# A change to a kernel

A Trainium2 kernel in raw Bass. Each change is traced through the code before it is run; then its result is given, and at the end why.

## The inputs

From the reference program:

~~~python
D_MODEL = 1024
BATCH = 1
SEQ = 1024
DEPTH = 1
ATTN_HEADS = 8
ATTN_KV_HEADS = 2
ATTN_HEAD_DIM = 64
WINDOW = 128
ATTN_BLOCK = 128
NUM_BUCKETS = 32
MAX_DISTANCE = 128
GLA_HEADS = 4
GLA_DK = 64
GLA_DV = 128
GLA_GATE_RANK = 16
GLA_GATE_NORM = 16.0
GLA_CHUNK = 64
D_FF = 4 * D_MODEL
EPS = 1e-6
N_MOD = 6
ATTN_Q = ATTN_HEADS * ATTN_HEAD_DIM
ATTN_KV = ATTN_KV_HEADS * ATTN_HEAD_DIM
GLA_K = GLA_HEADS * GLA_DK
GLA_V = GLA_HEADS * GLA_DV
SPLIT_SIZES = (ATTN_Q, ATTN_KV, ATTN_KV, GLA_K, GLA_K, GLA_V, GLA_V, GLA_GATE_RANK)
SPLIT_POINTS = tuple(int(s) for s in np.cumsum(SPLIT_SIZES)[:-1])
D_IN = int(sum(SPLIT_SIZES))
D_MIX = ATTN_Q + GLA_V
kernel_name = "hybrid_swa_gla_adaln_layer"
_drawn_inputs = setup_inputs
def setup_inputs(seed: int = 0) -> dict:
    key = jax.random.key(seed)
    ks = jax.random.split(key, 14)
    nrm = jax.random.normal
    f32 = jnp.float32
    return {
        "x": nrm(ks[0], (BATCH, SEQ, D_MODEL), f32),
        "c": nrm(ks[1], (BATCH, D_MODEL), f32),
        "w_ada": nrm(ks[2], (DEPTH, D_MODEL, N_MOD * D_MODEL), f32) * (0.5 * D_MODEL ** -0.5),
        "b_ada": nrm(ks[3], (DEPTH, N_MOD * D_MODEL), f32) * 0.01,
        "w_in": nrm(ks[4], (DEPTH, D_MODEL, D_IN), f32) * D_MODEL ** -0.5,
        "w_gate_up": nrm(ks[5], (DEPTH, GLA_GATE_RANK, GLA_K), f32) * GLA_GATE_RANK ** -0.5,
        "b_gate": nrm(ks[6], (DEPTH, GLA_K), f32) * 0.1,
        "gla_norm_g": 1.0 + 0.01 * nrm(ks[7], (DEPTH, GLA_DV), f32),
        "attn_sinks": nrm(ks[8], (DEPTH, ATTN_HEADS), f32) * 0.5,
        "rel_bias": nrm(ks[9], (NUM_BUCKETS, ATTN_HEADS), f32) * 0.5,
        "w_out": nrm(ks[10], (DEPTH, D_MIX, D_MODEL), f32) * D_MIX ** -0.5,
        "w_mlp_in": nrm(ks[11], (DEPTH, D_MODEL, D_FF), f32) * D_MODEL ** -0.5,
        "w_mlp_out": nrm(ks[12], (DEPTH, D_FF, D_MODEL), f32) * D_FF ** -0.5,
        "final_norm_g": 1.0 + 0.01 * nrm(ks[13], (D_MODEL,), f32),
    }
def setup_inputs(seed=0):
    import zlib
    import numpy as np
    out = dict(_drawn_inputs(seed))
    spreads = {}
    factors = {'b_ada': 3.586,
     'b_gate': 7.848,
     'gla_norm_g': 8.0,
     'attn_sinks': 8.0,
     'rel_bias': 3.143,
     'final_norm_g': 5.525}
    for name, (base, spread) in spreads.items():
        noise = np.random.default_rng([zlib.crc32(name.encode()), seed]).standard_normal(out[name].shape)
        drawn = base * np.exp(spread * noise) if base else spread * noise
        out[name] = __import__('jax').numpy.asarray(drawn.astype(out[name].dtype))
    for name, factor in factors.items():
        out[name] = (out[name] * factor).astype(out[name].dtype)
    return out
~~~

## The kernel

This version passes the check below. Parts that the changes do not touch are left out, as marked.

~~~python
import numpy as np
import concourse.bass as bass
from concourse import mybir
from concourse.alu_op_type import AluOpType as ALU
F32 = mybir.dt.float32
F32R = mybir.dt.float32r
I32 = mybir.dt.int32
ACT = mybir.ActivationFunctionType
AX = mybir.AxisListType
ds = bass.ds
P = 128
D = 1024
T = 1024
KT = D // P
NT = T // P
HALF = 512
HEADS = 8
DH = 64
BUCKETS = 32
MAX_DISTANCE = 128
GLA_HEADS = 4
DK = 64
DV = 128
CHUNK = 64
# ... lines 25 to 31 left out
Q0, K0, V0, QG0, KG0, VG0, GO0, Z0 = 0, 512, 640, 768, 1024, 1280, 1792, 2304
# ... lines 33 to 36 left out
SLOT_F, SLOT_T, SLOT_O, SLOT_M = 0, 5, 9, 13
# ... lines 38 to 65 left out
class Chain:
    def __init__(self, eng, sem):
        self.eng, self.sem, self.count, self.turn, self.per_turn = eng, sem, 0, None, 0
    def link(self, instruction):
        instruction.then_inc(self.sem, 1)
        self.count += 1
        if self.turn is None:
            self.eng.wait_ge(self.sem, self.count)
        else:
            self.eng.wait_ge(self.sem, self.turn * self.per_turn + self.count)
# ... lines 76 to 81 left out
def build(nc, x, c, w_ada, b_ada, w_in, w_gate_up, b_gate, gla_norm_g, attn_sinks, rel_bias,
# ... lines 83 to 86 left out
    w_in_d = w_in[0].rearrange("(k p) n -> p k n", p=P)
# ... lines 88 to 90 left out
    bias_rows = nc.dram_tensor("bias_rows", [HEADS, 384], F32, kind="Internal")
# ... lines 92 to 99 left out
    q_t = at(64, "q_t", [4, T])
    k_t = at(80, "k_t", [P + T])
    v_tok = at(84.5, "v_tok", [NT + 1, P])
    gq_t = at(89, "gq_t", [2, T])
# ... lines 104 to 106 left out
    bias_rev = at(113, "bias_rev", [HEADS, 2 * P])
# ... lines 108 to 115 left out
    prob = at(134, "prob", [HEADS, 2 * P])
# ... lines 117 to 120 left out
    bias = at(146, "bias", [HEADS, 2 * P])
# ... lines 122 to 127 left out
    a_mask = at(154, "a_mask", [GLA_HEADS, P])
    state_a = at(156, "state_a", [2, DV])
    state_b = at(157, "state_b", [2, DV])
# ... lines 131 to 136 left out
    gate1 = at(210, "gate1", [D])
# ... lines 138 to 149 left out
    b_gate_c = vec(2)
    b_col = vec(6 * KT)
    n_sink = vec(HEADS)
    rel_ext = vec(HEADS)
    decay, cum_last = vec(2 * NCH), vec(2 * NCH)
    ssq, var, lnv, rstd, newt = vec(NT), vec(NT), vec(NT), vec(NT), vec(NT)
    mx, nm, sd, es, rs, den = (vec(HEADS) for _ in range(6))
    gss, gvar, gln, grs, gnt = (vec(GLA_HEADS) for _ in range(5))
    decay3 = decay.rearrange("p (t c) -> p t c", t=2)
    cum_last3 = cum_last.rearrange("p (t c) -> p t c", t=2)
    bank = [nc.alloc_psum_tensor(f"bank{i}", [P, 512], F32) for i in range(8)]
    def sem(name):
        return nc.alloc_semaphore(name)
# ... lines 163 to 168 stand in the diff
    s_ada_b = sem("ada_b_landed")
    s_z_raw = sem("z_raw_landed")
    s_raw = [sem("raw_landed0"), sem("raw_landed1")]
    s_c_exp, s_ada_used, s_ada_sum, s_ada_full, s_gate_full, s_gate_copied, s_ada_col = (
        sem(n) for n in ("c_exp", "ada_used", "ada_summed", "ada_full", "gate_full", "gate_copied", "ada_col"))
    s_gated, s_hi, s_lo = (sem(n) for n in ("raw_gated", "slot_hi", "slot_lo"))
    s_full, s_free = sem("psum_full"), sem("psum_free")
    s_sq, s_var, s_root, s_nrm = (sem(n) for n in ("squares", "variance", "root", "normed"))
    s_set = sem("memsets")
    s_bias_full, s_bias_read = sem("bias_turned"), sem("bias_read")
    s_rows_full, s_rows, s_rows_out, s_bias = (
        sem(n) for n in ("bias_rows_full", "bias_rows_copied", "bias_rows_written", "bias_landed"))
    s_act = sem("act_stage")
    s_zhi, s_zlo = sem("z_hi_done"), sem("z_lo_done")
    s_gate_v, s_gate_s = sem("gates_by_vector"), sem("gates_by_scalar")
    s_g_copy, s_sg_sum, s_sigmoid = sem("g_out_copied"), sem("silu_summed"), sem("sigmoid_ready")
    s_sg_e, s_sg, s_sg_full = sem("silu_exp"), sem("silu_ready"), sem("g_out_full")
    s_sc_full, s_sc_free, s_nm, s_exp, s_pn = (
        sem(n) for n in ("scores_full", "scores_read", "neg_max", "exps", "probs_ready"))
    s_pt_full, s_pt_a, s_pt_v = sem("probs_t_full"), sem("probs_t_by_scalar"), sem("probs_t_by_vector")
    s_oa_full, s_oa_hi, s_oa_lo = sem("attn_out_full"), sem("attn_out_hi"), sem("attn_out_lo")
    s_at_full, s_at = sem("gla_a_full"), sem("gla_a_masked")
    s_ks_full, s_ks = sem("gla_ks_full"), sem("gla_ks_copied")
    s_ds_full, s_st_b, s_st_a = sem("gla_ds_full"), sem("state_b_ready"), sem("state_a_ready")
    s_go_full, s_gsq, s_gvar, s_grt, s_og = (
        sem(n) for n in ("gla_o_full", "gla_squares", "gla_variance", "gla_root", "gla_out_ready"))
    s_gt_full, s_gt_hi, s_gt_lo = sem("gla_out_t_full"), sem("gla_out_t_hi"), sem("gla_out_t_lo")
    s_x1 = [sem("x1_landed0"), sem("x1_landed1")]
    s_gfin = sem("final_gain_landed")
    s_d1, s_fin, s_out = sem("down_added"), sem("final_ready"), sem("out_written")
    s_vch, s_sch, s_pool = sem("vector_own"), sem("scalar_own"), sem("pool_own")
    s_gn, s_wg = sem("gla_gain_landed"), sem("w_gate_landed")
    gate_rows = {2: gate1, 5: gate2}
    b_rows = gate1[0:6 * KT, 0:P]
    onehot_sb = gate2[0:BUCKETS + 1, 0:384]
    rows_sb = gate2[0:HEADS, 512:512 + 384]
    gain_col = vec(1)
    LAND = 64
    block = nc.Block()
    with block:
        @block.sync
        def _(sp):
            sp.dma_start(c_in, c[0].rearrange("(p k) -> p k", k=KT)).then_inc(s_c, 16)
            def ada_first(part):
                for j in range(KT // 2):
                    sp.dma_start(ada_w_first[:, part * KT + 2 * j:part * KT + 2 * j + 2, :],
                                 w_ada_d[:, 2 * j:2 * j + 2, part * D:(part + 1) * D])\
                        .then_inc(s_ada_first[part * KT // 2 + j], 16)
            def fill(s, par, sources):
                if not isinstance(s, int) or s >= 2:
                    sp.wait_ge(s_lo, s - 1)
                for dst, src in sources(par):
                    sp.dma_start(dst, src).then_inc(s_raw[par], 16)
            def raw_k(par):
                return raw[:, par, :].rearrange("p (k c) -> p k c", k=KT)
            def q_columns(s):
# ... lines 225 to 249 stand in the diff
                    yield r[0:DH, 0:4, :], w_out_d[0:256, c0:c0 + 256].rearrange("(t p) n -> p t n", p=DH)
                    yield r[DH:P, 0:4, :], w_out_d[256:512, c0:c0 + 256].rearrange("(t p) n -> p t n", p=DH)
                    for j in range(2):
                        yield (r[:, 4 + 2 * j:6 + 2 * j, :],
                               w_out_d[512 + 256 * j:768 + 256 * j, c0:c0 + 256].rearrange("(t p) n -> p t n", p=P))
                return parts
            def down_rows(g, half):
                def parts(par):
                    for j in range(4):
# ... lines 259 to 265 stand in the diff
            shifted = bass.AP(tensor=bias_rows, offset=0, ap=[[1, P], [384, HEADS], [1, 2 * P]])
            sp.dma_start(bias_rev[:, :, :], shifted).then_inc(s_bias, 16)
            for s in range(4):
                fill(SLOT_T + s, (SLOT_T + s) % 2, columns(w_in_d, VG0 + 256 * s))
            fill(SLOT_O, SLOT_O % 2, out_rows(0))
            sp.wait_ge(s_oa_lo, NT)
            sp.wait_ge(s_gt_lo, NT)
            for h in range(2):
                for t in range(4 * h, 4 * h + 4):
                    sp.dma_start(x1[:, t, :], x_d[:, t, :]).then_inc(s_x1[h], 16)
                fill(SLOT_O + 1 + h, (SLOT_O + 1 + h) % 2, out_rows(256 * (1 + h)))
            fill(SLOT_O + 3, (SLOT_O + 3) % 2, out_rows(256 * 3))
            for half in range(2):
                fill(SLOT_M + half, (SLOT_M + half) % 2, columns(w_up_d, 256 * half))
            def pair(g):
                for half in range(2):
                    fill(SLOT_M + 2 + 4 * g + half, (SLOT_M + half) % 2,
                         columns(w_up_d, (g + 1) * GROUP + 256 * half))
                for half in range(2):
                    fill(SLOT_M + 4 + 4 * g + half, (SLOT_M + half) % 2, down_rows(g, half))
            with sp.Fori(0, NG - 1, 1) as g:
                pair(g)
            for half in range(2):
                fill(SLOT_LAST - 1 + half, (SLOT_M + half) % 2, down_rows(NG - 1, half))
            sp.wait_ge(s_lo, SLOT_O + 4)
            sp.dma_start(gate1[:, :], final_norm_g.rearrange("(a d) -> a d", a=1).broadcast_to([P, D]))\
                .then_inc(s_gfin, 16)
            for t in range(NT):
                sp.wait_ge(s_fin, t + 1)
                sp.dma_start(out_d[:, t, :], x1[:, t, :]).then_inc(s_out, 16)
            sp.wait_ge(s_out, 16 * NT)
        @block.gpsimd
        def _(pool):
            pool.memset(ones[:, :], 1.0).then_inc(s_set, 1)
            pool.wait_ge(s_set, 1)
            pool.memset(rel_ext[BUCKETS:BUCKETS + 1, :], LOWEST).then_inc(s_set, 1)
# ... lines 302 to 315 left out
                    pool.wait_ge(s_rows, 1)
                    pool.dma_start(bias_rows.ap(), rows_sb).then_inc(s_rows_out, 16)
            pool.wait_ge(s_ada_used, 6 * KT)
# ... lines 319 to 324 stand in the diff
                pool.wait_ge(s_pool, n + 1)
                pool.wait_ge(s_sg_e, n + 1)
                pool.tensor_tensor(silu_g[:, :], silu_g[:, :], g_low[:, :], ALU.add).then_inc(s_sg_sum, 1)
                pool.wait_ge(s_sigmoid, n + 1)
                pool.tensor_tensor(silu_g[:, :], g_copy[:, :], silu_g[:, :], ALU.mult).then_inc(s_sg, 1)
        @block.tensor
        def _(pe):
            def act(part):
                return act_lo if part else act_hi
            def wsl(part, par):
                return (w_lo if part else w_hi)[:, par, :]
            def stationary_half(par, half, g, turned=None):
                for m in range(2):
# ... lines 338 to 340 left out
                    for k in range(KT):
                        if turned is not None and m == 0:
                            pe.wait_ge(s_free, turned + k)
                        for a, b in ((0, 0), (0, 1), (1, 0)):
                            w = wsl(a, par)[:, k * 256 + m * P:k * 256 + m * P + P]
# ... lines 346 to 350 left out
            def stationary_weights(s, par, g):
                pe.wait_ge(s_lo, s + 1)
                for half in range(2):
                    stationary_half(par, half, g + 2 * half)
            def moving_weights(s, par, g, tiles, stat, kt, width, split_last=False):
                pe.wait_ge(s_lo, s + 1)
                for i, t in enumerate(tiles):
# ... lines 358 to 364 left out
                    for k in range(kt):
                        for a, b in ((0, 0), (0, 1), (1, 0)):
                            mm = pe.matmul(bank[i % 4][:, 0:width], stat(a, k, t),
                                           wsl(b, par)[:, k * width:(k + 1) * width],
# ... lines 369 to 373 left out
            def ada(part):
                acc = ada_acc[:, part % 2, :]
                if part in gate_rows:
# ... lines 377 to 379 left out
                    if part == 5:
                        pe.wait_ge(s_gate_copied, 1)
# ... lines 382 to 392 left out
            def turn_half(src, half, g, nrm):
                pe.wait_ge(s_nrm, nrm)
# ... lines 395 to 401 left out
            def turn_and_first_slot(src, norms, halves, first, s, par):
                for half in range(2):
# ... lines 404 to 406 left out
                    stationary_half(par, half, first[half], halves[half] + 1)
            pe.wait_ge(s_b_rows, 16)
            pe.wait_ge(s_ident, 16)
            pe.transpose(bank[5][:, 0:6 * KT], b_rows, ident[0:6 * KT, 0:6 * KT]).then_inc(s_b_full, 1)
# ... lines 411 to 417 stand in the diff
            for s in range(1, 5):
                stationary_weights(s, s % 2, G_F + 4 * s)
                ada(s + 1)
# ... lines 421 to 447 left out
            pe.wait_ge(s_gate_copied, 2)
# ... lines 449 to 457 left out
            def probs_turned(n, g):
                pe.wait_ge(s_pn, 2 * n + g + 1)
                for kb in range(2):
                    if g == 1:
                        pe.wait_ge((s_pt_a, s_pt_v)[kb], 2 * n + 1)
                    elif n > 0 and kb == 0:
                        pe.wait_ge(s_oa_lo, n)
                    elif kb == 1:
# ... lines 466 to 484 left out
            def front(n, g, first=False):
                for hp in (2 * g, 2 * g + 1):
                    if not first or hp >= 2:
                        pe.wait_ge(s_sc_free, 4 * n + hp - 1)
                    for j in range(2):
                        h = 2 * hp + j
                        t = h % 4
                        q = q_t[g * DH:(g + 1) * DH, t, tok(n)]
# ... lines 493 to 495 left out
                        else:
                            mm = pe.matmul(bank[hp % 2][:, j * 256:j * 256 + 256], q,
                                           k_t[g * DH:(g + 1) * DH, n * P:(n + 2) * P], start=True, stop=True)
# ... lines 499 to 505 stand in the diff
                                   start=True, stop=True)
                mm.then_inc(s_at_full, 1)
                if not first:
# ... lines 509 to 528 left out
            def gla_out_of(n):
                pe.wait_ge(s_at, n + 1)
                pe.wait_ge(s_ks, n + 1)
                for ch in range(2):
                    for h in range(GLA_HEADS):
                        r = slice(ch * CHUNK, ch * CHUNK + CHUNK)
                        gv = gv_tok[r, n, h * DV:(h + 1) * DV]
                        c0 = h // 2 * P
                        mm = pe.matmul(bank[(5, 7)[ch]][(h % 2) * DK:(h % 2) * DK + DK, c0:c0 + P],
                                       gks_tok[r, h * DK:(h + 1) * DK], gv, start=True, stop=True)
                mm.then_inc(s_ds_full, 1)
                for h in (0, 2, 1, 3):
                    if h == 1 and n > 0:
                        pe.wait_ge(s_gt_lo, n)
# ... lines 543 to 550 stand in the diff
                                       gq_t[r, h // 2, n * P + ch * CHUNK:n * P + (ch + 1) * CHUNK], state[r, h // 2, :],
                                       start=False, stop=True, skip_group_check=True)
                mm.then_inc(s_go_full, 1)
            pe.wait_ge(s_free, G_O)
            pe.wait_ge(s_gate_v, 10)
            front(0, 0, first=True)
            front(0, 1, first=True)
            pe.wait_ge(s_bias_read, 1)
# ... lines 559 to 578 left out
            with pe.Fori(0, 4, 2) as s:
                for j in range(2):
                    moving_weights(SLOT_O + s + j, (SLOT_O + j) % 2, G_O + 8 * (s + j), range(NT), tok_act, KT, 256,
# ... lines 582 to 603 left out
        def _(v):
            own = Chain(v, s_vch)
            def gate_slot(s, par, row, kt, width):
                o = raw[:, par, :].rearrange("p (k c) -> p k c", k=kt)
                v.tensor_tensor(o, o, row.unsqueeze(1).broadcast_to([P, kt, width]), ALU.mult).then_inc(s_gated, 1)
            def gate_out_slot(s, par, row):
                o = raw[:, par, :].rearrange("p (k c) -> p k c", k=KT)
                rows = row.unsqueeze(1).broadcast_to([P, KT // 2, 256])
                v.tensor_tensor(o[:, 0:KT // 2], o[:, 0:KT // 2], rows, ALU.mult)
                v.scalar_tensor_tensor(o[:, KT // 2:KT], o[:, KT // 2:KT], gain_col, rows, ALU.mult, ALU.mult)\
                    .then_inc(s_gated, 1)
            def split_lo(s, par):
                v.wait_ge(s_hi, s + 1)
                v.tensor_tensor(w_lo[:, par, :], raw[:, par, :], w_hi[:, par, :], ALU.subtract).then_inc(s_lo, 1)
            def landed(par, count):
                v.wait_ge(s_raw[par], count)
            def full(g):
                v.wait_ge(s_full, g + 1)
            def newton(y, vv, t):
                own.link(v.tensor_tensor(t, y, y, ALU.mult))
                own.link(v.tensor_tensor(t, t, vv, ALU.mult))
                own.link(v.tensor_scalar(t, t, -0.5, 1.5, ALU.mult, ALU.add))
                own.link(v.tensor_tensor(y, y, t, ALU.mult))
            def ada_part(part):
# ... lines 628 to 633 left out
                for k in range(KT):
# ... lines 635 to 641 left out
                    if k == 0:
                        ins = v.tensor_scalar(acc, w, cond[:, k:k + 1], None, ALU.mult)
                    else:
                        v.wait_ge(s_ada_used, part * KT + k)
                        ins = v.scalar_tensor_tensor(acc, w, cond[:, k:k + 1], acc, ALU.mult, ALU.add)
                    ins.then_inc(s_ada_used, 1)
# ... lines 648 to 656 left out
            def norm_var(half, norms):
                cols = slice(4 * half, 4 * half + 4)
                v.wait_ge(s_sq, norms + half + 1)
                v.tensor_scalar(var[:, cols], ssq[:, cols], 1.0 / D, EPS, ALU.mult, ALU.add).then_inc(s_var, 1)
            def norm_scale(src, dst, half, norms):
# ... lines 662 to 664 left out
                for t in range(4 * half, 4 * half + 4):
                    ins = v.tensor_scalar(dst[:, t, :], src[:, t, :], rstd[:, t:t + 1], None, ALU.mult)
                ins.then_inc(s_nrm, 1)
# ... lines 668 to 672 left out
            own.link(v.tensor_scalar(c_exp, c_exp, 1.0, None, ALU.add))
            own.link(v.reciprocal(c_exp, c_exp))
            own.link(v.tensor_tensor(cond, c_in, c_exp, ALU.mult))
# ... lines 676 to 678 left out
            v.tensor_copy(b_col, bank[5][:, 0:6 * KT]).then_inc(s_b_col, 1)
            ada_part(1)
            v.wait_ge(s_b_col, 1)
            norm_var(0, 0)
# ... lines 683 to 694 stand in the diff
                        buf, tile = dests[s][m]
                        dst = buf[:, tile, half * HALF:(half + 1) * HALF]
                    v.tensor_copy(dst, bank[2 * half + m][:, :]).then_inc(s_free, 1)
            for k in range(KT):
                norm_lo(0, k, G_N1_HALVES[0], 0)
                if k == 2:
                    norm_var(1, 0)
            norm_scale(x_in, x_nrm, 1, 0)
# ... lines 703 to 708 stand in the diff
            features(0, 1, G_F_FIRST[1])
            split_lo(2, 0)
            v.memset(v_tok[:, 0, :], 0.0)
# ... lines 712 to 724 left out
                full(G_Z + half)
                v.tensor_copy(z_t[0:RANK, half * HALF:(half + 1) * HALF], bank[half][0:RANK, :]).then_inc(s_free, 1)
            for half in range(2):
# ... lines 728 to 739 stand in the diff
                for tt in range(2):
                    y = cum[:, tt, :]
                    own.link(v.tensor_scalar(tmp_b[:, :], y, 0.0, None, ALU.min))
                    v.scalar_tensor_tensor(tmp_a[:, :], tmp_b[:, :], 2.0, y, ALU.mult, ALU.subtract).then_inc(s_gate_v, 1)
                    yield
                    v.wait_ge(s_gate_s, tt + 1)
                    own.link(v.tensor_tensor(y, tmp_b[:, :], tmp_a[:, :], ALU.subtract))
                    yield
                    for ch in range(NCH):
                        seg = cum[:, tt, ch * CHUNK:(ch + 1) * CHUNK]
                        ins = v.tensor_tensor_scan(seg, ones[:, 0:CHUNK], seg, 0.0, ALU.mult, ALU.add)
                        if ch == NCH // 2 - 1:
                            yield
                    ins.then_inc(s_gate_v, 1)
                    yield
                v.wait_ge(s_gate_v, 4)
                own.link(v.tensor_copy(cum_last3, cum[:, :, CHUNK - 1:T:CHUNK]))
                for tt in range(2):
                    yield
                    v.wait_ge(s_gate_s, 2 + 3 * tt + 2)
                    own.link(v.scalar_tensor_tensor(gq_t[:, tt, :], gq_t[:, tt, :], DK ** -0.5, tmp_a[:, :],
                                                    ALU.mult, ALU.mult))
                    c3 = cum[:, tt, :].rearrange("p (c t) -> p c t", t=CHUNK)
                    v.tensor_tensor(c3, cum_last3[:, tt, :].unsqueeze(2).broadcast_to([P, NCH, CHUNK]), c3,
                                    ALU.subtract).then_inc(s_gate_v, 1)
                    yield
# ... lines 766 to 786 stand in the diff
                for t in range(NT):
                    full(G_T + 8 * s + t)
                    src = bank[t % 4][:, 0:256]
                    v.tensor_copy(gv_tok[:, t, 256 * s:256 * s + 256], src).then_inc(s_free, 1)
                    next(gate_steps, None)
# ... lines 792 to 802 stand in the diff
                v.tensor_copy(prob_t[:, g, 1, :], bank[3][:, :]).then_inc(s_pt_v, 1)
            def scores(n, g, first=False):
                for j in range(2):
# ... lines 806 to 810 left out
                    v.scalar_tensor_tensor(prob[:, 2 * hp:2 * hp + 2, lo:256],
                                           bank[hp % 2][:, :].rearrange("p (h k) -> p h k", h=2)[:, :, lo:256],
                                           DH ** -0.5, bias[:, 2 * hp:2 * hp + 2, lo:256], ALU.mult, ALU.add)\
# ... lines 814 to 816 left out
                own.link(v.tensor_reduce(mx[:, h], prob[:, h, :], AX.X, ALU.max))
                own.link(v.scalar_tensor_tensor(nm[:, h], mx[:, h], -1.0, n_sink[:, h], ALU.mult, ALU.min))
                v.tensor_tensor(sd[:, h], nm[:, h], n_sink[:, h], ALU.subtract).then_inc(s_nm, 1)
            def normalise(n, g):
                h = slice(4 * g, 4 * g + 4)
                v.wait_ge(s_exp, 2 * n + g + 1)
                own.link(v.tensor_tensor(den[:, h], rs[:, h], es[:, h], ALU.add))
                own.link(v.reciprocal(den[:, h], den[:, h]))
                for i in range(4 * g, 4 * g + 4):
                    ins = v.tensor_scalar(prob[:, i, :], prob[:, i, :], den[:, i:i + 1], None, ALU.mult)
                ins.then_inc(s_pn, 1)
# ... lines 828 to 830 left out
            def gla_mask(n):
                for hh in range(2):
                    ins = v.copy_predicated(a_mask[:, hh:GLA_HEADS:2, :],
                                            tri[:, :].bitcast(I32).unsqueeze(1).broadcast_to([P, 2, P]),
                                            bank[(5, 7)[hh]][:, 0:2 * P].rearrange("p (h q) -> p h q", h=2))
                ins.then_inc(s_at, 1)
            def gla_state_b(n):
                v.wait_ge(s_ds_full, n + 1)
                for tt in range(2):
                    ins = v.scalar_tensor_tensor(state_b[:, tt, :], state_a[:, tt, :], dec(n, 0, tt),
                                                 bank[5][:, tt * P:(tt + 1) * P], ALU.mult, ALU.add)
                ins.then_inc(s_st_b, 1)
            def dec(n, ch, tt):
                return decay[:, ds(tt * NCH + 2 * n + ch, 1)]
            def gla_next_state(n):
                v.wait_ge(s_gsq, n + 1)
                v.tensor_scalar(gvar, gss, 1.0 / DV, EPS, ALU.mult, ALU.add).then_inc(s_gvar, 1)
                v.wait_ge(s_st_b, n + 1)
                for tt in range(2):
                    ins = v.scalar_tensor_tensor(state_a[:, tt, :], state_b[:, tt, :], dec(n, 1, tt),
                                                 bank[7][:, tt * P:(tt + 1) * P], ALU.mult, ALU.add)
                ins.then_inc(s_st_a, 1)
            def gla_finish(n):
# ... lines 854 to 856 left out
                for h in range(GLA_HEADS):
                    ins = v.scalar_tensor_tensor(gla_out[:, h, :], bank[(6, 4)[h % 2]][:, h // 2 * P:(h // 2 + 1) * P],
                                                 grs[:, h:h + 1], silu_g[:, h * DV:(h + 1) * DV], ALU.mult, ALU.mult)
                ins.then_inc(s_og, 1)
            def mix_attn(n):
                mix(act_lo[:, 0:4, ds(n * P, P)], act_hi[:, 0:4, ds(n * P, P)], bank[2], s_oa_hi, n + 1, s_oa_lo)
            def mix_gla(n):
                mix(act_lo[:, 4:8, ds(n * P, P)], act_hi[:, 4:8, ds(n * P, P)], bank[4], s_gt_hi, n + 1, s_gt_lo)
            own.link(v.memset(prob[:, :, 0:P], LOWEST))
            scores(0, 0, first=True)
            scores(0, 1, first=True)
            v.wait_ge(s_at_full, 1)
            gla_mask(0)
# ... lines 870 to 875 stand in the diff
                turned(n - 1, 0)
                scores(n, 0)
                turned(n - 1, 1)
# ... lines 879 to 888 left out
                own.leave(NT - 1)
            turned(NT - 1, 0)
            turned(NT - 1, 1)
# ... lines 892 to 895 left out
            split_lo(SLOT_O, SLOT_O % 2)
            def gated_out_slot(i):
                so = SLOT_O + i
                landed(so % 2, LAND * (so // 2 + 1))
                gate_out_slot(so, so % 2, gate1[:, 256 * i:256 * (i + 1)])
                split_lo(so, so % 2)
            for s in range(4):
# ... lines 903 to 916 left out
                elif s == 2:
# ... lines 918 to 920 left out
            def up_lo(g, buf, stage, tiles=range(8)):
                for i in tiles:
# ... lines 923 to 927 left out
                    if i == 3:
                        yield 0
                yield 1
# ... lines 931 to 937 left out
            def split_gated(s, par, half):
                landed(par, LAND * (s // 2 + 1) if isinstance(s, int) else s * (LAND // 2) + (LAND if par == 0 else LAND // 2))
                gate_slot(s, par, gate2[:, half * 512:half * 512 + 512], GROUP // P, 512)
# ... lines 941 to 974 left out
            v.wait_ge(s_gate_copied, 2)
# ... lines 976 to 983 left out
            def final_var(t):
                v.wait_ge(s_sq, 4 + t + 1)
                v.tensor_scalar(var[:, t:t + 1], ssq[:, t:t + 1], 1.0 / D, EPS, ALU.mult, ALU.add).then_inc(s_var, 1)
# ... lines 987 to 1001 left out
        def _(a):
            a.preload_act_table_set("natural_log_exp_and_others")
            own = Chain(a, s_sch)
            def split_hi(s, par, used, gated=None):
                if gated is not None:
                    a.wait_ge(s_gated, gated)
                else:
                    count = (LAND * (s // 2 + 1) if isinstance(s, int)
                             else s * (LAND // 2) + (LAND if par == 0 else LAND // 2))
                    a.wait_ge(s_raw[par], count)
                if used is not None:
                    a.wait_ge(s_full, used)
                a.activation(w_hi[:, par, :], raw[:, par, :], ACT.Copy).then_inc(s_hi, 1)
            def root(y, vv, t):
                own.link(a.activation(t, vv, ACT.Ln))
                return a.activation(y, t, ACT.Exp, scale=-0.5)
            def squares(src, dst, half, ready):
                for t in range(4 * half, 4 * half + 4):
                    a.wait_ge(*ready(t))
                    ins = a.activation(dst[:, t, :], src[:, t, :], ACT.Square, accum_out=ssq[:, t:t + 1])
                ins.then_inc(s_sq, 1)
# ... lines 1023 to 1026 left out
            def norm_hi(half, k, g, shift, scale):
                b = bank[(g + k) % 4][:, :]
                a.wait_ge(s_full, g + k + 1)
                own.link(a.activation(b, b, ACT.Identity, bias=ada_col[:, shift * KT + k:shift * KT + k + 1],
                                      scale=ada_col[:, scale * KT + k:scale * KT + k + 1]))
                a.activation(act_hi[:, k, half * HALF:(half + 1) * HALF], b, ACT.Copy).then_inc(s_act, 1)
# ... lines 1033 to 1047 left out
            a.activation(z_hi[:, :, :], z_raw[:, :, :], ACT.Copy).then_inc(s_zhi, 1)
            def gate_copy(row, nth):
                a.wait_ge(s_gate_full, nth)
                for h in range(2):
                    ins = a.activation(row[:, h * 512:(h + 1) * 512], bank[5 + h][:, :], ACT.Copy)
                ins.then_inc(s_gate_copied, 1)
            for s in range(2, 7):
                split_hi(s, s % 2, G_F + 4 * (s - 1))
                if s == 3:
                    gate_copy(gate1, 1)
            a.wait_ge(s_rows_out, 16)
            gate_copy(gate2, 2)
            for tt in range(2):
                a.wait_ge(s_gate_v, 2 * tt + 1)
                own.link(a.activation(tmp_a[:, :], tmp_a[:, :], ACT.Exp))
                a.activation(tmp_a[:, :], tmp_a[:, :], ACT.Ln, bias=ones[:, 0:1]).then_inc(s_gate_s, 1)
            a.wait_ge(s_gate_v, 4)
            own.link(a.activation(decay3, cum[:, :, CHUNK - 1:T:CHUNK], ACT.Exp, scale=1.0 / GATE_NORM))
            for tt in range(2):
                if tt == 1:
                    a.wait_ge(s_gate_v, 7)
                a.activation(tmp_a[:, :], cum[:, tt, :], ACT.Exp, scale=1.0 / GATE_NORM).then_inc(s_gate_s, 1)
                a.activation(tmp_b[:, :], cum[:, tt, :], ACT.Exp, scale=-1.0 / GATE_NORM).then_inc(s_gate_s, 1)
                if tt == 0:
# ... lines 1072 to 1077 stand in the diff
                a.activation(prob_t[:, g, 0, :], bank[2][:, :], ACT.Copy).then_inc(s_pt_a, 1)
            def exps(n, g):
                a.wait_ge(s_nm, 2 * n + g + 1)
                for h in range(4 * g, 4 * g + 4):
                    a.activation(prob[:, h, :], prob[:, h, :], ACT.Exp, bias=nm[:, h:h + 1], accum_out=rs[:, h:h + 1])
                a.activation(es[:, 4 * g:4 * g + 4], sd[:, 4 * g:4 * g + 4], ACT.Exp).then_inc(s_exp, 1)
            def keys(n):
                a.wait_ge(s_ks_full, n + 1)
                a.activation(gks_tok[:, :], bank[6][:, 0:2 * P], ACT.Copy).then_inc(s_ks, 1)
            def mix_hi(tiles, n, b, wait, done):
                a.wait_ge(wait, n + 1)
                a.activation(act_hi[:, tiles, ds(n * P, P)], b[:, :].rearrange("p (t q) -> p t q", t=4), ACT.Copy)\
                    .then_inc(done, 1)
            def gla_squares(n):
                a.wait_ge(s_go_full, n + 1)
                for h in range(GLA_HEADS):
                    ins = a.activation(gla_out[:, h, :], bank[(6, 4)[h % 2]][:, h // 2 * P:(h // 2 + 1) * P], ACT.Square, accum_out=gss[:, h:h + 1])
                ins.then_inc(s_gsq, 1)
            def silu_exp(n):
# ... lines 1097 to 1099 left out
                a.activation(g_copy[:, :], bank[3][:, :], ACT.Copy).then_inc(s_g_copy, 1)
                own.link(a.activation(silu_g[:, :], bank[3][:, :], ACT.Abs))
                own.link(a.activation(silu_g[:, :], silu_g[:, :], ACT.Exp, scale=-1.0))
                a.activation(silu_g[:, :], silu_g[:, :], ACT.Ln, bias=ones[:, 0:1]).then_inc(s_sg_e, 1)
# ... lines 1104 to 1109 left out
            keys(0)
            exps(0, 0)
            silu_exp(0)
            exps(0, 1)
# ... lines 1114 to 1122 stand in the diff
                exps(n, 1)
                mix_hi(slice(4, 8), n - 1, bank[4], s_gt_full, s_gt_hi)
                keys(n)
# ... lines 1126 to 1134 stand in the diff
            a.wait_ge(s_sg_full, 2 * NT)
            split_hi(SLOT_O, SLOT_O % 2, None, gated=1)
            split_hi(SLOT_O + 1, (SLOT_O + 1) % 2, None, gated=2)
            split_hi(SLOT_O + 2, SLOT_O % 2, G_O + 8, gated=3)
            split_hi(SLOT_O + 3, (SLOT_O + 1) % 2, G_O + 16, gated=4)
# ... lines 1140 to 1148 left out
            def up_hi(base_group, buf, tiles):
                for i in tiles:
# ... lines 1151 to 1153 left out
                    own.link(a.activation(b, b, ACT.Relu))
                    own.link(a.activation(b, b, ACT.Square))
                    a.activation(hid_hi[:, buf, 2 * slot + m, half * HALF:(half + 1) * HALF], b, ACT.Copy)\
# ... lines 1157 to 1175 left out
            with a.Fori(0, NG - 2, 2) as g:
                own.enter(0, 32)
                own.turn = g
                own.per_turn = 16
                group_turn(g, 1, False)
                group_turn(g + 1, 0, False)
                own.per_turn = 32
                own.leave(turns)
# ... lines 1184 to 1189 left out
_INS = ["x", "c", "w_ada", "b_ada", "w_in", "w_gate_up", "b_gate", "gla_norm_g", "attn_sinks", "rel_bias",
# ... lines 1191 to 1205 left out
~~~

## The check

Each version is built for the chip and then run in the instruction-level simulator with its race detector on. The run must end, and the outputs must be finite and agree with the reference within bounds. A version can fail by a data race, a semaphore race, a deadlock, NaN or inf, wrong values, a read of memory that it has not written, or a refusal by the build. The simulator fills memory that was never written with NaN and refuses most reads of bytes that still belong to an earlier tile.

## Change 1, to the kernel above

~~~diff
--- before.py
+++ after.py
@@ -163,6 +163,8 @@
     s_c, s_const, s_small = sem("c_landed"), sem("const_landed"), sem("small_landed")
     s_x = [sem(f"x_landed{i}") for i in range(NT)]
     s_ada_first = [sem(f"ada_first_landed{i}") for i in range(KT)]
+    s_zeros = sem("mask_and_state_zeros")
+    s_sink = sem("sinks_landed")
     s_ident = sem("identity_landed")
     s_b_rows, s_b_full, s_b_col = sem("b_rows_landed"), sem("b_col_full"), sem("b_col_ready")
     s_ada_w = [sem(f"ada_w_landed{i}") for i in range(4)]
@@ -225,25 +227,25 @@
                 return lambda par: [(raw_k(par)[:, :, m * P + g * DH:m * P + g * DH + DH],
                                      w_in_d[:, :, Q0 + g * 256 + (2 * s + m) * DH:Q0 + g * 256 + (2 * s + m) * DH + DH])
                                     for m in range(2) for g in range(2)]
+            def columns(w, c0, width=256):
+                return lambda par: [(raw_k(par)[:, 2 * j:2 * j + 2, :], w[:, 2 * j:2 * j + 2, ds(c0, width)])
+                                    for j in range(4)]
             ada_first(0)
             sp.dma_start(b_rows, b_ada[0].rearrange("(k p) -> k p", p=P)).then_inc(s_b_rows, 16)
             sp.dma_start(ident[:, :], identity).then_inc(s_ident, 16)
-            fill(0, 0, q_columns(0))
+            sp.dma_start(onehot_sb, bucket_onehot).then_inc(s_small, 16)
+            sp.dma_start(rel_ext[0:BUCKETS, :], rel_bias).then_inc(s_small, 16)
+            fill(0, 0, columns(w_in_d, QG0))
             ada_first(1)
             for t in range(NT):
                 sp.dma_start(x_in[:, t, :], x_d[:, t, :]).then_inc(s_x[t], 16)
-            fill(1, 1, q_columns(1))
+            fill(1, 1, q_columns(0))
             sp.dma_start(tri[:, :], chunk_causal).then_inc(s_const, 16)
             sp.dma_start(rev[:, :], reversal).then_inc(s_const, 16)
-            sp.dma_start(onehot_sb, bucket_onehot).then_inc(s_small, 16)
-            sp.dma_start(rel_ext[0:BUCKETS, :], rel_bias).then_inc(s_small, 16)
-            sp.dma_start(n_sink, attn_sinks[0:1, :].broadcast_to([P, HEADS])).then_inc(s_small, 16)
+            sp.dma_start(n_sink, attn_sinks[0:1, :].broadcast_to([P, HEADS])).then_inc(s_sink, 16)
             with nc.allow_non_contiguous_dma(reason="256 gate biases, one a partition"):
-                sp.dma_start(b_gate_c, b_gate[0].rearrange("(t p) -> p t", p=P)).then_inc(s_small, 16)
+                sp.dma_start(b_gate_c, b_gate[0].rearrange("(t p) -> p t", p=P)).then_inc(s_sink, 16)
                 sp.dma_start(z_raw[:, :, :], w_in_d[:, :, Z0:Z0 + RANK]).then_inc(s_z_raw, 16)
-            def columns(w, c0, width=256):
-                return lambda par: [(raw_k(par)[:, 2 * j:2 * j + 2, :], w[:, 2 * j:2 * j + 2, ds(c0, width)])
-                                    for j in range(4)]
             def out_rows(c0):
                 def parts(par):
                     r = raw_k(par)
@@ -259,7 +261,8 @@
                         yield (raw[:, par, j * 512:(j + 1) * 512],
                                w_down_d[ds(g * GROUP + j * P, P), half * 512:half * 512 + 512])
                 return parts
-            for s, c0 in ((2, K0), (3, QG0), (4, KG0)):
+            fill(2, 0, q_columns(1))
+            for s, c0 in ((3, K0), (4, KG0)):
                 fill(s, s % 2, columns(w_in_d, c0))
             sp.wait_ge(s_rows_out, 16)
             sp.wait_ge(s_free, G_F_FIRST[1])
@@ -319,6 +322,9 @@
             pool.dma_start(w_gate[0:RANK, :], w_gate_up[0]).then_inc(s_wg, 16)
             with nc.allow_non_contiguous_dma(reason="128 gains, one a partition"):
                 pool.dma_start(gain_col, gla_norm_g[0].rearrange("(p a) -> p a", a=1)).then_inc(s_gn, 16)
+            pool.wait_ge(s_gate_v, 10)
+            pool.memset(a_mask[:, :, :], 0.0).then_inc(s_zeros, 1)
+            pool.memset(state_a[:, :, :], 0.0).then_inc(s_zeros, 1)
             for n in range(NT):
                 pool.wait_ge(s_g_copy, n + 1)
                 pool.tensor_scalar(g_low[:, :], g_copy[:, :], -1.0, 0.0, ALU.mult, ALU.max).then_inc(s_pool, 1)
@@ -411,7 +417,7 @@
             pe.wait_ge(s_set, 2)
             ada(0)
             ada(1)
-            pe.wait_ge(s_small, 64)
+            pe.wait_ge(s_small, 32)
             pe.matmul(bank[7][0:HEADS, 0:384], rel_ext[0:BUCKETS + 1, :], onehot_sb, start=True, stop=True)\
                 .then_inc(s_rows_full, 1)
             turn_and_first_slot(x_nrm, 0, G_N1_HALVES, G_F_FIRST, 0, 0)
@@ -499,7 +505,7 @@
                     mm.then_inc(s_sc_full, 1)
             def gla_scores(n, first=False):
                 if not first:
-                    pe.wait_ge(s_st_a, n + 1)
+                    pe.wait_ge(s_st_a, n)
                 for h in range(GLA_HEADS):
                     r = slice((h % 2) * DK, (h % 2) * DK + DK)
                     mm = pe.matmul(bank[(5, 7)[h % 2]][:, h // 2 * P:(h // 2 + 1) * P], gk_t[r, h // 2, tok(n)], gq_t[r, h // 2, tok(n)],
@@ -543,8 +549,13 @@
                     gv = gv_tok[:, n, h * DV:(h + 1) * DV]
                     pe.matmul(out_cols(h, slice(0, P)), a_mask[:, h, :], gv, start=(h < 2), stop=False,
                               skip_group_check=True)
-                for ch, ready, state in ((0, s_st_a, state_a), (1, s_st_b, state_b)):
-                    pe.wait_ge(ready, n + 1)
+                for ch, state in enumerate((state_a, state_b)):
+                    if ch == 1:
+                        pe.wait_ge(s_st_b, n + 1)
+                    elif n > 0:
+                        pe.wait_ge(s_st_a, n)
+                    else:
+                        pe.wait_ge(s_zeros, 2)
                     for h in range(GLA_HEADS):
                         r = slice((h % 2) * DK, (h % 2) * DK + DK)
                         mm = pe.matmul(out_cols(h, slice(ch * CHUNK, (ch + 1) * CHUNK)),
@@ -683,12 +694,12 @@
             norm_scale(x_in, x_nrm, 0, 0)
             ada_column(0, 2)
             ada_column(1, 2)
-            dests = {0: [(q_t, 0), (q_t, 1)], 1: [(q_t, 2), (q_t, 3)], 3: [(gq_t, 0), (gq_t, 1)],
+            dests = {0: [(gq_t, 0), (gq_t, 1)], 1: [(q_t, 0), (q_t, 1)], 2: [(q_t, 2), (q_t, 3)],
                      4: [(gk_t, 0), (gk_t, 1)]}
             def features(s, half, g):
                 for m in range(2):
                     full(g + m)
-                    if s == 2:
+                    if s == 3:
                         dst = (k_t[:, P + half * HALF:P + (half + 1) * HALF] if m == 0 else
                                gks_t[:, 0, half * HALF:(half + 1) * HALF])
                     else:
@@ -703,6 +714,7 @@
             split_lo(1, 1)
             v.wait_ge(s_rows_full, 1)
             v.tensor_copy(rows_sb, bank[7][0:HEADS, 0:384]).then_inc(s_rows, 1)
+            v.wait_ge(s_nrm, 2)
             features(0, 0, G_F_FIRST[0])
             for k in range(KT):
                 norm_lo(1, k, G_N1_HALVES[1], KT)
@@ -728,12 +740,14 @@
                 full(G_V + half)
                 v.tensor_copy(v_tok[:, 1 + 4 * half:5 + 4 * half, :], bank[2 + half][:, :].rearrange("p (t d) -> p t d", t=4))\
                     .then_inc(s_free, 1)
+            v.wait_ge(s_sink, 32)
             for tt in range(2):
                 for half in range(2):
                     i = 2 * tt + half
                     full(G_G + i)
                     v.tensor_scalar(cum[:, tt, half * HALF:(half + 1) * HALF], bank[i][:, :], b_gate_c[:, tt:tt + 1],
                                     None, ALU.add).then_inc(s_free, 1)
+            v.tensor_scalar(n_sink, n_sink, -1.0, None, ALU.mult)
             v.wait_ge(s_free, G_T)
             v.wait_ge(s_bias_full, 1)
             def gates():
@@ -766,21 +780,6 @@
                     v.wait_ge(s_gate_s, 2 + 3 * tt + 3)
                     v.tensor_tensor(gks_t[:, tt, :], gk_t[:, tt, :], tmp_a[:, :], ALU.mult).then_inc(s_gate_v, 1)
                     v.tensor_tensor(gk_t[:, tt, :], gk_t[:, tt, :], tmp_b[:, :], ALU.mult).then_inc(s_gate_v, 1)
-                yield
-                v.wait_ge(s_small, 64)
-                own.link(v.tensor_scalar(n_sink, n_sink, -1.0, None, ALU.mult))
-                v.wait_ge(s_gate_v, 10)
-                v.wait_ge(s_gate_s, 8)
-                for i in range(4):
-                    ins = v.tensor_copy(bias[:, 2 * i:2 * i + 2, :],
-                                        bank[4 + i][:, :].rearrange("p (h k) -> p h k", h=2))
-                    if i % 2 == 1 and i < 3:
-                        yield
-                ins.then_inc(s_bias_read, 1)
-                v.wait_ge(s_bias_read, 1)
-                own.link(v.memset(a_mask[:, :, :], 0.0))
-                v.memset(state_a[:, :, :], 0.0).then_inc(s_st_a, 1)
-                yield
             gate_steps = gates()
             next(gate_steps)
             for s in range(2):
@@ -792,11 +791,9 @@
                 split_lo(s + SLOT_T + 2, (s + SLOT_T) % 2)
             for _ in gate_steps:
                 pass
-            landed(SLOT_O % 2, LAND * (SLOT_O // 2 + 1))
-            v.wait_ge(s_gate_copied, 1)
-            v.wait_ge(s_gn, 16)
-            gate_out_slot(SLOT_O, SLOT_O % 2, gate1[:, 0:256])
             v.wait_ge(s_free, G_O)
+            v.wait_ge(s_bias_read, 1)
+            v.wait_ge(s_zeros, 2)
             v.wait_ge(s_lo, SLOT_O)
             def turned(n, g):
                 v.wait_ge(s_pt_full, 4 * n + 2 * g + 2)
@@ -870,6 +867,10 @@
             normalise(0, 0)
             gla_state_b(0)
             normalise(0, 1)
+            landed(SLOT_O % 2, LAND * (SLOT_O // 2 + 1))
+            v.wait_ge(s_gate_copied, 1)
+            v.wait_ge(s_gn, 16)
+            gate_out_slot(SLOT_O, SLOT_O % 2, gate1[:, 0:256])
             LINKS = 12
             with v.Fori(1, NT, 1) as n:
                 own.enter(n - 1, LINKS)
@@ -1072,6 +1073,11 @@
                     split_hi(SLOT_T + 2, SLOT_T % 2, G_T + 8)
                 a.wait_ge(s_gate_v, 5 + 3 * tt)
                 a.activation(tmp_a[:, :], cum[:, tt, :], ACT.Exp, scale=1.0 / GATE_NORM).then_inc(s_gate_s, 1)
+            a.wait_ge(s_gate_v, 10)
+            for i in range(4):
+                ins = a.activation(bias[:, 2 * i:2 * i + 2, :], bank[4 + i][:, :].rearrange("p (h k) -> p h k", h=2),
+                                   ACT.Copy)
+            ins.then_inc(s_bias_read, 1)
             split_hi(SLOT_T + 3, (SLOT_T + 1) % 2, G_T + 16)
             def turned(n, g):
                 a.wait_ge(s_pt_full, 4 * n + 2 * g + 1)
@@ -1114,9 +1120,9 @@
             with a.Fori(1, NT, 1) as n:
                 own.enter(n - 1, 3)
                 turned(n - 1, 0)
+                turned(n - 1, 1)
                 gla_squares(n - 1)
                 sigmoid(n - 1)
-                turned(n - 1, 1)
                 exps(n, 0)
                 gla_root(n - 1)
                 mix_hi(slice(0, 4), n - 1, bank[2], s_oa_full, s_oa_hi)
@@ -1126,9 +1132,9 @@
                 silu_exp(n)
                 own.leave(NT - 1)
             turned(NT - 1, 0)
+            turned(NT - 1, 1)
             gla_squares(NT - 1)
             sigmoid(NT - 1)
-            turned(NT - 1, 1)
             gla_root(NT - 1)
             mix_hi(slice(0, 4), NT - 1, bank[2], s_oa_full, s_oa_hi)
             mix_hi(slice(4, 8), NT - 1, bank[4], s_gt_full, s_gt_hi)
~~~

### Trace

1. Hunks in order.
   - New semaphores `s_zeros` and `s_sink`.
   - SP: `columns` is defined earlier; `onehot_sb` and `rel_ext` loads move up; slot 0 becomes `QG0`, slots 1 and 2 the two q halves, slot 3 `K0`, slot 4 `KG0`; `n_sink` and `b_gate_c` count on `s_sink`.
   - Pool: memsets of `a_mask` and `state_a` after `s_gate_v` 10.
   - PE: `s_small` 64 becomes 32; `s_st_a` waits drop by one; `s_zeros` is used at n = 0.
   - Vector: `dests` and the K slot change; `s_nrm` 2 is awaited before `features(0, 0)`; `s_sink` 32 is awaited; `n_sink` is negated earlier without a link; bias copy and memsets leave `gates()`; `gate_out_slot` moves after `normalise(0, 1)`.
   - Scalar: copies banks 4 to 7 into `bias`; `turned(.., 1)` moves before `gla_squares`.

2. Slot counts. `q_columns` yields 2 × 2 = 4 DMAs and `columns` yields 4, so every slot still adds 64, which equals `LAND`. `fill(2..4)` still waits `s_lo` at 1, 2, 3. `columns` is now defined before `fill(0, ...)`. The slot widths stay 256. `dests` has keys 0, 1, 2, 4 and `if s == 3` takes K0, so columns and destinations agree: QG to `gq_t`, q(0) to `q_t` tiles 0 and 1, q(1) to tiles 2 and 3, K and V to `k_t` and `gks_t`.

3. Does any reader take K/V too early now that they arrive one slot later? The V turn is in left-out lines after the slot 1 to 4 loop. Its results use banks 2 and 3 (`bank[2 + half]`), the banks of half 1 of slot 4, copied out by `features`. Reusing them safely needs slot 4's copies, which follow slot 3's on Vector. The exact wait is not printed, but bank reuse demands at least that much.

4. `gq_t` occupies 89 to 97 KiB and is now written at slot 0. Could it bury something alive? The added `v.wait_ge(s_nrm, 2)` orders the write behind `norm_scale(x_in, x_nrm, 1, 0)`, Vector's last read of `x_in`. Scalar's squares precede it through `norm_var`, which waits `s_sq` 2. The place of `x_in` and `x_nrm` is left out. One hint is printed: SP waits `s_free` at `G_F_FIRST[1]` before loading `bias_rev` at 113, which fits `x_nrm` lying around 113. If `gq_t` shared bytes with `x_nrm` half 1, PE would still be due to read them. This stays the unseen point, with no printed line against the change. The ring for ada parts 2 to 5 is live through slot 3, and the old slot 3 write to `gq_t` came during that life, so an overlap there is unlikely.

5. Early loads. Old and new places of `onehot_sb` and `rel_ext` have no SP wait between them, because `fill` waits only for s ≥ 2. The ordering against other engines is therefore as weak or strong as it was. Two DMAs give `s_small` 32, the full count PE awaits. The DMA page of the Trainium skill says only the full 16 per DMA means that all data landed; 32 is both in full.

6. `b_gate_c` and `n_sink`: their reads formerly hung on PE's `s_small` 64. Now `v.wait_ge(s_sink, 32)` stands before the first printed `b_gate_c` read, and 16 + 16 = 32. A left-out wait for `s_small` 64 would hang, but none is printed.

7. `v.tensor_scalar(n_sink, n_sink, -1.0, ...)` has lost its link. Is its later read by `scores` ordered? The VectorE page warns that a same-engine read after write is not safe by DRAIN alone. Later Vector instructions in `gates()` increment `s_gate_v` and `own`, and Vector waits `s_gate_v` 4 before `scores`. VectorE is strict FIFO by the PSUM page, so the later completion covers the negation. `Chain.link` counts are formed as the code is written, so dropping two links shifts count and wait together; `enter` takes its base in left-out lines.

8. `s_gate_v` reaches: 2 per tt gives 4, then 3 per tt gives 10. The last group waits `s_gate_s` 8 before `gks_t`, so count 10 implies the removed `s_gate_s` 8. It also follows Vector's `s_bias_full` 1 wait. Hence Scalar's copy of banks 4 to 7 is behind PE's writes, and behind the last `tmp_a`/`tmp_b` reads. PE waits `s_bias_read` 1 after the two fronts, which use only banks 0 and 1. The copy is PSUM to SBUF fp32 on ScalarE, a legal pair.

9. Deadlock at the copy? Scalar now waits `s_gate_v` 10 before `split_hi(8)`, and Vector's `split_lo(8)` needs that. `gates()` now has 4 yields per tt in the first loop (8) and 2 per tt in the second (4), 12 in all, so the 13th `next` finishes it. One `next` precedes the loops, eight run at s = 0, and the 13th is at s = 1, t = 3. Count 10 is issued before `split_lo(8)`, and `full(G_T + 11)` there concerns slot 6, which was split earlier. The loop closes without a cycle.

10. Zeros. `a_mask` spans 154 to 156 and `state_a` 156 to 157; `bias` spans 146 to 154, so Scalar's copy and Pool's memsets do not touch. Pool's wait for 10 is no later dependency of Vector's gates. Vector waits `s_zeros` 2 before `copy_predicated` and `gla_state_b(0)`; PE reads `a_mask` behind `s_at`, and `state_a` at n = 0 behind `s_zeros` 2. Both operands are SBUF, legal for Pool.

11. `s_st_a`: the initial increment is gone, so `gla_next_state(n)` leaves it at n + 1. `gla_scores(1)` waits 1, meeting `gla_next_state(0)`; a middle `gla_scores(4)` waits 4, and `gla_scores(7)` waits 7. Each means banks 5 and 7 were read for turn n − 1. `gla_out_of(n)` waits n for n > 0. Its `n > 0` test repeats the form of `if h == 1 and n > 0` in the same function. `gla_state_b(n)` reads the previous `state_a` behind `s_ds_full`, which PE raises after that `s_st_a` wait.

12. Moved gate slot. Slot 9 fills after `s_lo` 8 and lands at 64 × 5 = 320 on `s_raw[1]`; `s_gate_copied` and `s_gn` come from earlier work. Scalar uses `s_gated` 1 only after its loop. No loop instruction waits for it in between.

13. Scalar's `turned(n - 1, 1)` before `gla_squares(n - 1)`: could PE need squares before raising `s_pt_full` 4(n−1)+3? `probs_turned(.., 1)` awaits `s_pn`, `s_pt_a` 2(n−1)+1 and `s_pt_v`, all given by the first `turned` pair or the turn before. Vector itself awaits `s_pt_full` 4(n−1)+4 in `turned(n - 1, 1)` before any of the left-out calls that can hold `gla_next_state`. PE therefore already had to raise it without work derived from `s_gsq` passing through Vector. The transposes' kb = 1 wait and PE's loop order are left out, but `silu_exp(n - 1)` ends the previous trip. No cycle shows. `prob_t` keeps its `s_pt_full` guard.

14. Weighing. No printed line fails. The riskiest new access is the slot 0 write of `gq_t`, closed for `x_in` by `s_nrm` 2; the leftover risk is an overlay or a wait in left-out lines, giving a race first and a hang second. The forecast is a pass.

Verdict before the run: it passes the check (chance of passing: 77 in 100).

### Result

The version passed the check.

## Why change 1 passed

A near version failed with a data race:

~~~text
RaceCondition: Single-core race (core 0)
WRITE(gq_t_57) without proper synchronization with prior op READ(x_in_52) which is DVE instruction #48, but this WRITE is only synchronized with DVE instructions through #45.
Prior Instruction I-5086 : DVE TensorScalarPtr out=[dt.float32@x_nrm_53_set+6144:[[8192, 128], [1, 1024]]] in=[dt.float32@x_in_52_set+6144:[[8192, 128], [1, 1024]], dt.float32@small_96_set+232:[[400, 128], [1, 1]]] op0=AluOpType.mult reverse0=False op1=AluOpType.bypass reverse1=False apply_transpose=False is_tensor_scalar_addr=False is_scalar_tensor_tensor=False is_tensor_tensor_scan=False negate_second_output=False 
[cut]
~~~

From that version to this one (the hunks that bear on the fault; 10 others are left out):

~~~diff
--- before.py
+++ after.py
@@ -706,4 +715,5 @@
             v.wait_ge(s_rows_full, 1)
             v.tensor_copy(rows_sb, bank[7][0:HEADS, 0:384]).then_inc(s_rows, 1)
+            v.wait_ge(s_nrm, 2)
             features(0, 0, G_F_FIRST[0])
             for k in range(KT):
~~~

The easiest break is the new slot 0 destination. `dests` now sends slot 0 to `gq_t`, so `features(0, 0, G_F_FIRST[0])` writes those bytes early. The line that keeps it right is `v.wait_ge(s_nrm, 2)`.

The near version lacks that wait. Its message names the WRITE of `gq_t_57` against DVE #48, a `TensorScalarPtr` that reads `x_in_52` at offset 6144, with Vector synchronised only through #45. 6144 / 1024 is tile 6, so #48 belongs to `norm_scale(x_in, x_nrm, 1, 0)`, which increments `s_nrm` only after tile 7. The message thus shows that `gq_t` and tile 6 share bytes.

The write's `full(g + m)` follows PE work on half 0, which needs half 0's norm only. That gives no order behind half 1's reads. Count 2 does, since each half adds one.

Before the change slot 0 went to `q_t`, and `gq_t` was written at slot 3. PE's work for that slot came after both halves had been turned, behind `pe.wait_ge(s_nrm, nrm)`. The deciding rule, from the message, is that the checker wants a wait even between two Vector instructions. That this write after read harms a chip was not run.

The trace in hindsight. The forecast was right, with two slips that do not touch it. Step 6 is false for `n_sink`: its read in `gates()` formerly stood behind Vector's own `v.wait_ge(s_small, 64)`, which the diff deletes; only the `b_gate_c` read relied on PE's wait. The last sentence of step 11 holds for the `s_st_a` wait in `gla_scores(n)` alone: in `gla_out_of(n)`, which it had just named, `s_ds_full` is raised before the `s_st_a` wait. Step 4 decided it: it closed the `gq_t` write, which step 14 names as riskiest, with `s_nrm` 2, the line the near version lacks. It left the place of `x_in` open; the message settles that `gq_t` overlaps tile 6.

Recounted and holding: 13 `next` calls (step 9), `s_gate_v` 10 and `s_gate_s` 8 (step 8), 320 on `s_raw[1]` (step 12).

Steps 3, 6 and 13, the `x_nrm` part of step 4, the `enter` remark in step 7 and the loop claim in step 12 rested partly on left-out lines. The pass settles those for the simulator, not for a chip.

To carry over. When a reorder of slots makes a buffer be written earlier, find which old tiles share its bytes and check that a wait covers the last of their reads, even when reader and writer are both on the Vector engine.
